# A change to a kernel

A Trainium2 kernel in Tile. Each change is traced through the code before it is run; then its result is given, and at the end why.

## The inputs

From the reference program:

~~~python
D_MODEL = 1024
BATCH = 1
SEQ = 512
DEPTH = 1
CTX_LEN = 256
GRID_W = 64
CHUNK = 128
ROWS_PER_CHUNK = CHUNK // GRID_W
EPS = 1e-6
SSD_HEAD_DIM = 64
SSD_HEADS = D_MODEL // SSD_HEAD_DIM
SSD_WIDTH = SSD_HEADS * SSD_HEAD_DIM
SSD_GROUPS = 4
SSD_STATE = 128
SSD_CONV = 3
DT_MIN = 0.001
DT_MAX = 0.1
GN = SSD_GROUPS * SSD_STATE
N_XBC = SSD_WIDTH + 2 * GN
N_SCAN = N_XBC + 2 * SSD_HEADS
MLP_WIDTH = D_MODEL
MLP_GROUP_DIM = 128
MLP_GROUPS = MLP_WIDTH // MLP_GROUP_DIM
N_IN = N_SCAN + SSD_WIDTH + 2 * MLP_WIDTH + 2 * D_MODEL
N_EXPERTS = 16
EXPERT_FF = D_MODEL
CAPACITY_FACTOR = 2
kernel_name = 'hybrid_ssd_gmlp_ecmoe_dit_prefix'
_first_inputs = setup_inputs
_narrow_inputs = setup_inputs
~~~

The reference program's inputs, by name, type and shape:

~~~text
x: float32 [1, 512, 1024]
c: float32 [1, 1024]
ctx: float32 [1, 256, 1024]
c_ctx: float32 [1024]
ada_w: float32 [1, 1024, 6144]
ada_b: float32 [1, 6144]
norm1_w: float32 [1, 1024]
norm2_w: float32 [1, 1024]
w_in: float32 [1, 1024, 7200]
conv_w: float32 [1, 3, 2048]
conv_b: float32 [1, 2048]
dt_bias: float32 [1, 2, 16]
a_log: float32 [1, 2, 16]
d_skip: float32 [1, 16]
ssd_norm_w: float32 [1, 1024]
sgu_ln_w: float32 [1, 1024]
sgu_ln_b: float32 [1, 1024]
w_s: float32 [1, 8, 128, 128]
b_s: float32 [1, 8, 128]
w_pa: float32 [1, 1024, 1024]
w_pb: float32 [1, 1024, 1024]
w_o: float32 [1, 1024, 1024]
router_w: float32 [1, 1024, 16]
w_gate: float32 [1, 16, 1024, 1024]
w_up: float32 [1, 16, 1024, 1024]
w_down: float32 [1, 16, 1024, 1024]
final_norm_w: float32 [1024]
~~~

## The kernel

This version passes the check below. Parts that the changes do not touch are left out, as marked.

~~~python
from contextlib import ExitStack, nullcontext
import concourse.bass as bass
import concourse.tile as tile
from concourse import mybir
from concourse._compat import with_exitstack
F32 = mybir.dt.float32
F32R = mybir.dt.float32r
BF = mybir.dt.bfloat16
I32 = mybir.dt.int32
I16 = mybir.dt.int16
AF = mybir.ActivationFunctionType
OP = mybir.AluOpType
PSUM = bass.MemoryType.PSUM
DRAM = bass.MemoryType.DRAM
EPS = 1e-6
GELU_C = 0.7978845608028654
GELU_K = 0.044715
NT = 4
NK = 8
NG = 4
NE = 16
NF = 7
NW = 6
AHEAD = 3
SEGB, RBB, EB, GQB = 2, 2, 2, 1
LAST = ((0, 512, 4), (512, 896, 4), (896, 1024, 4))
ONACT = (1, 3)
@with_exitstack
def tile_backbone(
    ctx: ExitStack,
    tc: tile.TileContext,
    x, c, ctx_tok, c_ctx, ada_w, ada_b, norm1_w, norm2_w, w_in, conv_w, conv_b, dt_bias, a_log,
    d_skip, ssd_norm_w, sgu_ln_w, sgu_ln_b, w_s, b_s, w_pa, w_pb, w_o, router_w,
    w_gate, w_up, w_down, final_norm_w, out,
):
    nc = tc.nc
    V, S, G, T = nc.vector, nc.scalar, nc.gpsimd, nc.tensor
    load = nc.sync.dma_start
    def dram(t, off, ap):
        return bass.AP(tensor=t.tensor, offset=t.offset + off, ap=ap)
    def row_bc(t, off=0, n=1024):
        return dram(t, off, [[0, 128], [1, n]])
    xr, outr = x.rearrange("b s d -> (b s) d"), out.rearrange("b s d -> (b s) d")
    cr = ctx_tok.rearrange("b s d -> (b s) d")
    W = w_in.rearrange("l k n -> (l k) n")
    ADA = ada_w.rearrange("l k n -> (l k) n")
    con = ctx.enter_context(tc.tile_pool(name="con", bufs=1))
    wp = ctx.enter_context(tc.tile_pool(name="wp", bufs=2))
    big = ctx.enter_context(tc.tile_pool(name="big", bufs=2))
    es_s = ExitStack()
    sp = es_s.enter_context(tc.tile_pool(name="sp", bufs=2))
    drp = ctx.enter_context(tc.tile_pool(name="drp", bufs=1, space=DRAM))
    es_mid, es_hl, es_xm, es_xmc = ExitStack(), ExitStack(), ExitStack(), ExitStack()
    mid = es_mid.enter_context(tc.tile_pool(name="mid", bufs=1, side="right"))
    hl = es_hl.enter_context(tc.tile_pool(name="hl", bufs=2, side="right"))
    xmp = es_xm.enter_context(tc.tile_pool(name="xmp", bufs=1, side="right"))
    xcp = es_xmc.enter_context(tc.tile_pool(name="xcp", bufs=1, side="right"))
    def wtile():
        return wp.tile([128, 2048], F32, name="w")
    def split(hi, lo, src, lo_eng=None):
        S.copy(hi, src)
        (lo_eng or V).tensor_sub(lo, src, hi.bitcast(F32))
    def wsplit(hi, lo, src, lo_eng=None):
        with tc.high_priority():
            split(hi, lo, src, lo_eng)
    jp = sp.tile([128, 128], I32, bufs=1)
    G.iota(jp, pattern=[[1, 128]], base=0, channel_multiplier=-1)
    ident = con.tile([128, 128], F32)
    V.tensor_scalar(ident, jp, 0.0, None, op0=OP.is_equal)
    vr = sp.tile([128, 128], F32, bufs=1)
    def rows(r0, t, off, n, way=nc.gpsimd):
        way.dma_start(vr[r0:r0 + n, :], dram(t, off, [[128, n], [1, 128]]))
    rows(0, c, 0, 8, nc.scalar)
    rows(8, c_ctx, 0, 8, nc.scalar)
    rows(16, norm1_w, 0, 8, nc.scalar)
    rows(24, ada_b, 0, 16, nc.scalar)
    xt = big.tile([128, NT, 1024], F32, name="F")
    for t in range(NT):
        load(xt[:, t, :], xr[t * 128:(t + 1) * 128, :])
    rows(40, conv_w, 0, 48)
    rows(88, conv_b, 0, 16)
# ... lines 82 to 84 left out
    CW, CB, SNW, LNW, LNB = 40, 88, 104, 112, 120
    le = sp.tile([128, 128], F32, bufs=1)
    ge = sp.tile([128, 128], F32, bufs=1)
    lt = sp.tile([128, 128], F32, bufs=1)
    gt = sp.tile([128, 128], F32, bufs=1)
    ones = mid.tile([128, 128], F32)
    identr = mid.tile([128, 128], F32R)
    V.tensor_scalar(le, jp, 0.0, None, op0=OP.is_ge)
    V.tensor_scalar(ge, jp, 0.0, None, op0=OP.is_le)
    V.tensor_scalar(gt, jp, 0.0, None, op0=OP.is_lt)
    V.tensor_scalar(lt, jp, 0.0, None, op0=OP.is_gt)
    V.tensor_scalar(identr, jp, 0.0, None, op0=OP.is_equal)
    G.memset(ones, 1.0)
    jm = sp.tile([128, 32], I32, bufs=1)
    G.iota(jm, pattern=[[1, 32]], base=128, channel_multiplier=-1)
    V.tensor_scalar(jm, jm, 31, None, op0=OP.bitwise_and)
    sel32 = con.tile([128, 32], F32)
    V.tensor_scalar(sel32, jm, 0.0, None, op0=OP.is_equal)
    i16 = con.tile([16, 16], BF)
    V.tensor_scalar(i16, jm[:16, :16], 0.0, None, op0=OP.is_equal)
    alog = sp.tile([128, 32], F32, bufs=1)
    nc.gpsimd.dma_start(alog, row_bc(a_log, 0, 32))
    dtb = sp.tile([128, 1], F32, bufs=1)
    G.memset(dtb, 0.0)
    nc.gpsimd.dma_start(dtb[0:32, :], dram(dt_bias, 0, [[1, 32], [1, 1]]))
    dsk = sp.tile([128, NK], F32, bufs=1)
    for s in range(2):
        nc.gpsimd.dma_start(dsk[64 * s:64 * s + 64, :], dram(d_skip, s, [[0, 64], [2, NK]]))
    def rsqrt(o, v, scr, n):
        a, y = scr
        V.tensor_scalar(a.bitcast(I32), v.bitcast(I32), 1, None, op0=OP.logical_shift_right)
        V.tensor_scalar(y.bitcast(I32), a.bitcast(I32), -1.0, float(0x5F3759DF), op0=OP.mult, op1=OP.add)
        V.tensor_mul(a, y, y)
        V.tensor_mul(a, a, v)
        V.scalar_tensor_tensor(a, a, -10.0 / 3, a, op0=OP.add, op1=OP.mult)
        V.scalar_tensor_tensor(y, a, 5.0, y, op0=OP.add, op1=OP.mult)
        V.tensor_mul(a, y, y)
        V.scalar_tensor_tensor(a, a, -0.5 * 0.375 ** 3, v, op0=OP.mult, op1=OP.mult)
        V.scalar_tensor_tensor(o, a, 1.5 * 0.375, y, op0=OP.add, op1=OP.mult)
    def conv(pl, pc, m, dl, dc):
        w0, w1, w2 = (hv[:, CW + 16 * k + m:CW + 16 * k + m + 1] for k in range(3))
        b = hv[:, CB + m:CB + m + 1]
        for p, k, d in ((pl, 512, dl), (pc, 256, dc)):
            if p is None:
                continue
            tm = sp.tile([128, 512], F32, name="tm")[:, :k]
            S.activation(tm, p, AF.Identity, bias=b, scale=w1)
            V.scalar_tensor_tensor(tm[:, 1:k], p[:, 0:k - 1], w0, tm[:, 1:k], op0=OP.mult, op1=OP.add)
            V.scalar_tensor_tensor(tm[:, 0:k - 1], p[:, 1:k], w2, tm[:, 0:k - 1], op0=OP.mult, op1=OP.add)
            S.activation(d, tm, AF.Tanh)
            V.scalar_tensor_tensor(d, d, 1.0, tm, op0=OP.add, op1=OP.mult)
    es_p = ExitStack()
    ps = es_p.enter_context(tc.tile_pool(name="ps", bufs=4, space=PSUM))
    def acc():
        return ps.tile([128, 512], F32, name="acc")
    def aux():
        return ps.tile([128, 512], F32, name="aux")
    with tc.tile_pool(name="st", bufs=2) as st:
        vc = mid.tile([128, 128], F32)
        hv = sp.tile([128, 128], F32, bufs=1)
        pv = aux()
        T.transpose(pv[:, :40], vr[:40, :], ident[:40, :40])
        V.tensor_copy(vc[:, :40], pv[:, :40])
        V.tensor_scalar(hv[:, :40], vc[:, :40], 0.5, None, op0=OP.mult)
        adc = sp.tile([128, NK], F32, bufs=1)
        V.tensor_scalar(adc, vc[:, 32:40], 1.0, None, op0=OP.add)
        scp = mid.tile([128, NK, 32], F32)
        V.memset(scp, 0.0)
        th = st.tile([128, 16], F32)
        S.activation(th, hv[:, 0:16], AF.Tanh)
        for s in range(2):
            V.scalar_tensor_tensor(scp[:, :, s], th[:, 8 * s:8 * s + 8], 1.0, hv[:, 8 * s:8 * s + 8],
                                   op0=OP.add, op1=OP.mult)
        aw, wr = {}, {}
        def load_ada(kt):
            aw[kt] = wtile() if kt % 2 else st.tile([128, 2048], F32, name="aw", bufs=1)
            a4 = aw[kt].rearrange("p (k s j) -> p k s j", k=NK, s=2)
            for s in range(2):
                load(a4[:, :, s, :], dram(ADA, s * 1024 + kt * 128, [[6144, 128], [6144 * 128, NK], [1, 128]]))
        def load_g0(kt):
            wr[kt] = st.tile([128, 512], F32, name="w0", bufs=AHEAD)
            r = slice(kt * 128, kt * 128 + 128)
            load(wr[kt][:, 0:256], W[r, 0:256])
            load(wr[kt][:, 256:384], W[r, 1024:1152])
            load(wr[kt][:, 384:512], W[r, 1536:1664])
        ct = st.tile([128, 4096], F32, bufs=1)
        load_ada(0)
        load_g0(0)
        for t in range(2):
            load(ct[:, t * 1024:(t + 1) * 1024], cr[t * 128:(t + 1) * 128, :])
        for kt in range(1, AHEAD):
            load_ada(kt)
            load_g0(kt)
        ss = st.tile([128, 6], F32)
        rr = st.tile([128, 6], F32)
        sc1 = st.tile([128, 6], F32)
        sc2 = st.tile([128, 6], F32)
        toks = [xt[:, t, :] for t in range(NT)] + [ct[:, t * 1024:(t + 1) * 1024] for t in range(2)]
        junk = st.tile([128, 1024], BF, bufs=1)
        for grp in ((0, 4), (4, 6)):
            sl = slice(*grp)
            for t in range(*grp):
                S.activation(junk, toks[t], AF.Square, accum_out=ss[:, t:t + 1])
            V.tensor_scalar(ss[:, sl], ss[:, sl], 1.0 / 1024, EPS, op0=OP.mult, op1=OP.add)
            rsqrt(rr[:, sl], ss[:, sl], (sc1[:, sl], sc2[:, sl]), 0)
            for t in range(*grp):
                if t in ONACT:
                    S.activation(toks[t], toks[t], AF.Copy, scale=rr[:, t:t + 1])
                else:
                    V.tensor_scalar(toks[t], toks[t], rr[:, t:t + 1], None, op0=OP.mult)
        mod = sp.tile([128, NK, 4], F32, bufs=1)
        def gemv(kt):
            a3 = aw[kt].rearrange("p (k n) -> p k n", k=NK)
            p = aux()
            for kk in range(NK):
                q = kk % 4
                T.matmul(p[32 * q:32 * q + 32, :256], scp[:, kk, :], a3[:, kk, :], start=kk < 4, stop=kk >= 4)
            ar = st.tile([128, 256], F32, name="ar")
            V.tensor_copy(ar, p[:, :256])
            p = aux()
            for s in range(2):
                T.matmul(p[:, 2 * s:2 * s + 2], ar[:, s * 128:(s + 1) * 128], sel32[:, 0:2], start=True, stop=True)
            V.tensor_scalar(mod[:, kt, 0:2], p[:, 0:2], vc[:, 24 + kt:25 + kt], None, op0=OP.add)
            V.tensor_scalar(mod[:, kt, 2:4], p[:, 2:4], adc[:, kt:kt + 1], vc[:, 16 + kt:17 + kt],
                            op0=OP.add, op1=OP.mult)
            if kt + AHEAD < NK:
                load_ada(kt + AHEAD)
        gemv(0)
        xT = big.tile([128, NK, 512], F32, name="F")
        cT = ct[:, 2048:].rearrange("p (k t) -> p k t", k=NK)
        for kt in range(NK):
            p = aux()
            for t in range(NT):
                T.transpose(p[:, t * 128:(t + 1) * 128], xt[:, t, kt * 128:(kt + 1) * 128], ident)
            S.copy(xT[:, kt, :], p)
        for k2 in range(NK // 2):
            p = aux()
            for j in range(2):
                for t in range(2):
                    T.transpose(p[:, (2 * j + t) * 128:(2 * j + t + 1) * 128],
                                ct[:, t * 1024 + (2 * k2 + j) * 128:t * 1024 + (2 * k2 + j + 1) * 128], ident)
            V.tensor_copy(cT[:, 2 * k2:2 * k2 + 2, :], p)
        xmh = xmp.tile([128, NK, 512], F32R, name="xmh")
        xml = xmp.tile([128, NK, 512], F32R, name="xml")
        xch = xcp.tile([128, NK, 256], F32R)
        xcl = xcp.tile([128, NK, 256], F32R)
        acc0 = [acc() for _ in range(4)]
        accc = [aux() for _ in range(2)]
        cslot = [accc[0][:, 0:256], accc[1][:, 0:256], accc[0][:, 256:512]]
        def modulate(kt):
            if kt + AHEAD < NK:
                load_g0(kt + AHEAD)
            wh = hl.tile([128, 1024], F32R, name="wh")[:, :512]
            wl = hl.tile([128, 1024], F32R, name="wl")[:, :512]
            split(wh, wl, wr[kt])
            V.tensor_scalar(xT[:, kt, :], xT[:, kt, :], mod[:, kt, 2:3], mod[:, kt, 0:1], op0=OP.mult, op1=OP.add)
            split(xmh[:, kt, :], xml[:, kt, :], xT[:, kt, :])
            V.tensor_scalar(cT[:, kt, :], cT[:, kt, :], mod[:, kt, 3:4], mod[:, kt, 1:2], op0=OP.mult, op1=OP.add)
            split(xch[:, kt, :], xcl[:, kt, :], cT[:, kt, :])
            return wh, wl
        def project0(kt, wh, wl):
            st_, sp_ = kt == 0, kt == NK - 1
            for b in range(4):
                bs = slice(b * 128, (b + 1) * 128)
                T.matmul(acc0[b], wh[:, bs], xmh[:, kt, :], start=st_, stop=False)
                T.matmul(acc0[b], wh[:, bs], xml[:, kt, :], start=False, stop=False)
                T.matmul(acc0[b], wl[:, bs], xmh[:, kt, :], start=False, stop=sp_)
            for b in range(3):
                bs = slice(b * 128, (b + 1) * 128)
                first = st_ and b < 2
                T.matmul(cslot[b], wh[:, bs], xch[:, kt, :], start=first, stop=False, skip_group_check=True)
                T.matmul(cslot[b], wh[:, bs], xcl[:, kt, :], start=False, stop=False, skip_group_check=True)
                T.matmul(cslot[b], wl[:, bs], xch[:, kt, :], start=False, stop=sp_, skip_group_check=True)
        pv = aux()
        T.transpose(pv[:, :128], vr, ident)
        V.tensor_copy(vc[:, 40:], pv[:, 40:128])
        V.tensor_scalar(hv[:, 40:], vc[:, 40:], 0.5, None, op0=OP.mult)
        gemv(1)
        nxt = modulate(0)
        for kt in range(NK):
            cur = nxt
            if kt + 2 < NK:
                gemv(kt + 2)
            if kt + 1 < NK:
                nxt = modulate(kt + 1)
            project0(kt, *cur)
        y = big.tile([128, NK, 512], F32, name="F")
        grp = {}
        def new_group(g):
            grp[g] = dict(
                BT=sp.tile([128, 512], F32, name="BT"), CT=sp.tile([128, 512], F32, name="CT"),
                xk=sp.tile([128, NT, 256], F32, name="xk"), bk=sp.tile([128, NT, 128], F32, name="bk"),
                xck=sp.tile([128, 2, 256], F32, name="xck"), bck=sp.tile([128, 2, 128], F32, name="bck"))
            return grp[g]
        def to_tokens(src, csrc, dst, cdst):
            p = aux()
            for t in range(NT):
                T.transpose(p[:, t * 128:(t + 1) * 128], src[:, t * 128:(t + 1) * 128], ident)
            S.copy(dst, p.rearrange("p (t n) -> p t n", t=NT))
            p = aux()
            for t in range(2):
                T.transpose(p[:, t * 128:(t + 1) * 128], csrc[:, t * 128:(t + 1) * 128], ident)
            V.tensor_copy(cdst, p[:, :256].rearrange("p (t n) -> p t n", t=2))
        def finish(g, kind, pl, pc):
            d = grp[g]
            m = (2 * g, 2 * g + 1, 8 + g, 12 + g)[kind]
            dl = (y[:, 2 * g, :], y[:, 2 * g + 1, :], d["BT"], d["CT"])[kind]
            cx = sp.tile([128, 256], F32, name="cx") if kind < 3 else None
            conv(pl, pc, m, dl, cx)
            if kind < 2:
                cs = slice(kind * 128, kind * 128 + 128)
                to_tokens(dl, cx, d["xk"][:, :, cs], d["xck"][:, :, cs])
            elif kind == 2:
                to_tokens(dl, cx, d["bk"], d["bck"])
        new_group(0)
        for b in range(4):
            finish(0, b, acc0[b], cslot[b] if b < 3 else None)
    es_d = ExitStack()
    sd = es_d.enter_context(tc.tile_pool(name="sd", bufs=2))
    def hl_tile(a, b):
        return [hl.tile([128, 1024], F32R, name=n)[:, :a * b].rearrange("p (a b) -> p a b", a=a) for n in ("wh", "wl")]
    def block(p, wh, wl, rh, rl):
        for kt in range(NK):
            T.matmul(p, wh[:, kt, :], rh[:, kt, :], start=kt == 0, stop=False)
            T.matmul(p, wh[:, kt, :], rl[:, kt, :], start=False, stop=False)
            T.matmul(p, wl[:, kt, :], rh[:, kt, :], start=False, stop=kt == NK - 1)
    def w_cols(src, c0, n):
        return dram(src, c0, [[src.shape[1], 128], [128 * src.shape[1], NK], [1, n]])
    scr = sd.tile([128, 2, 512], F32, name="seg", bufs=SEGB).rearrange("p a b -> p (a b)")
    dtw = scr[:, :256].rearrange("p (k n) -> p k n", k=NK)
    load(dtw, w_cols(W, 2048, 32))
    scr = sd.tile([128, 2, 512], F32, name="seg", bufs=SEGB).rearrange("p a b -> p (a b)")
    dth = scr[:, :768]
    for o, n, parts in ((0, 512, (xT,)), (512, 256, (xch.bitcast(F32), xcl.bitcast(F32)))):
        p = acc()[:, :n]
        ops = [(k, a) for k in (0, 4) for a in parts]
        for i, (k, a) in enumerate(ops):
            for q in range(4):
                T.matmul(p[32 * q:32 * q + 32, :], dtw[:, k + q, :], a[:, k + q, :],
                         start=i == 0, stop=i == len(ops) - 1)
        V.tensor_scalar(dth[:, o:o + n], p, dtb[:, 0:1], None, op0=OP.add)
    p = aux()
    for t in range(6):
        T.matmul(p[:, 32 * t:32 * t + 32], dth[:, 128 * t:128 * t + 128], sel32, start=True, stop=True)
    dt = sp.tile([128, 6, 32], F32, bufs=1)
    dA = sp.tile([128, 6, 32], F32, bufs=1)
    w2 = sp.tile([128, 6, 32], F32, bufs=1)
    cd = sp.tile([128, 6, 32], F32, bufs=1)
    cum = sp.tile([128, NT, 32], F32, bufs=1)
    scr = sd.tile([128, 2, 512], F32, name="seg", bufs=SEGB).rearrange("p a b -> p (a b)")
# ... lines 335 to 337 left out
    S.activation(db, db, AF.Exp, scale=-1.0)
    V.tensor_scalar(dc, db, 2.0, None, op0=OP.add)
# ... lines 340 to 345 left out
    V.scalar_tensor_tensor(de, de, 1.0, db, op0=OP.add, op1=OP.mult)
    V.tensor_scalar(da, da, 0.0, None, op0=OP.max)
    V.scalar_tensor_tensor(dt.rearrange("p t h -> p (t h)"), de, 2.0, da, op0=OP.mult, op1=OP.add)
    S.activation(alog, alog, AF.Exp)
    V.scalar_tensor_tensor(dA, dt, -1.0, alog[:, None, :].to_broadcast([128, 6, 32]), op0=OP.mult, op1=OP.mult)
    p = aux()
    pc3 = p[:, 0:128].rearrange("p (t h) -> p t h", h=32)
    pe3 = p[:, 128:320].rearrange("p (t h) -> p t h", h=32)
    for s, (cu, en) in enumerate(((le, gt), (ge, lt))):
        h = slice(16 * s, 16 * s + 16)
        T.matmul(pc3[:, :, h], cu, dA[:, 0:NT, h], start=True, stop=True)
        T.matmul(pe3[:, :, h], en, dA[:, :, h], start=True, stop=True)
    T.matmul(p[:, 320:512], ones, dA.rearrange("p t h -> p (t h)"), start=True, stop=True)
    V.tensor_copy(cum, pc3)
    S.activation(w2, pe3, AF.Exp)
    V.tensor_mul(w2, w2, dt)
    S.activation(cd, p[:, 320:512].rearrange("p (t h) -> p t h", h=32), AF.Exp)
    p = aux()
    for t in range(NT):
        T.transpose(p[:32, 128 * t:128 * t + 128], cum[:, t, :], ident)
    scr = sd.tile([128, 2, 512], F32, name="seg", bufs=SEGB)
    V.tensor_scalar(scr[:32, 0, :], p[:32, :], -1.0, None, op0=OP.mult)
    cumd = drp.tile([32, 512], F32)
    load(cumd, scr[:32, 0, :])
    def cum_rows(m):
        rf = sd.tile([128, 2, 512], F32, name="seg", bufs=SEGB)
        rb = sd.tile([128, 2, 512], F32, name="rb", bufs=RBB)
        for r, h in ((rf, 2 * m), (rb, 2 * m + 16)):
            a = cumd[h:h + 2, :]
            load(r, bass.AP(tensor=a.tensor, offset=a.offset, ap=[[0, 128], [512, 2], [1, 512]]))
        E = []
        for s in range(2):
            e = sd.tile([128, 512], F32, name=f"E{s}", bufs=EB)
            for hh in range(2):
                h = 16 * s + 2 * m + hh
                load(e[64 * hh:64 * hh + 64, :], cumd[h:h + 1, :].to_broadcast([64, 512]))
            E.append(e)
        return rf, rb, E
    nxt_rows = cum_rows(0)
    def bc4(a, n):
        return a[:, :, :, None].to_broadcast([128, a.shape[1], 4, n])
    def ssd_group(g):
        nonlocal nxt_rows
        d = grp[g]
        cb = aux()
        for t in range(NT):
            ts_ = slice(t * 128, t * 128 + 128)
            T.matmul(cb[:, ts_], d["BT"][:, ts_], d["CT"][:, ts_], start=True, stop=True)
        H = []
        for s in range(2):
            hs = slice(16 * s + 4 * g, 16 * s + 4 * g + 4)
            xw = sd.tile([128, NT, 256], F32, name="xw")
            G.tensor_mul(xw[:, 0:2].rearrange("p t (h q) -> p t h q", h=4),
                         d["xck"].rearrange("p t (h q) -> p t h q", h=4), bc4(w2[:, 4:6, hs], 64))
            p = aux().rearrange("p (t n) -> p t n", t=2)
            for t in range(2):
                T.matmul(p[:, t, :], d["bck"][:, t, :], xw[:, t, :], start=True, stop=True)
            hin = sd.tile([128, NT, 256], F32, name="hin")
            H.append(hin)
            def cdb(t):
                return cd[:, t, hs, None].to_broadcast([128, 4, 64])
            def h4(a):
                return a.rearrange("p (h q) -> p h q", h=4)
            i0, o0 = (0, 1) if s == 0 else (1, 0)
            first = 0 if s == 0 else 3
            V.tensor_mul(h4(hin[:, first, :]), h4(p[:, i0, :]), cdb(4 + o0))
            V.tensor_add(hin[:, first, :], hin[:, first, :], p[:, o0, :])
            xw = sd.tile([128, NT, 256], F32, name="xw")
            t0 = 0 if s == 0 else 1
            G.tensor_mul(xw[:, 0:3].rearrange("p t (h q) -> p t h q", h=4),
                         d["xk"][:, t0:t0 + 3].rearrange("p t (h q) -> p t h q", h=4), bc4(w2[:, t0:t0 + 3, hs], 64))
            order = (0, 1, 2) if s == 0 else (3, 2, 1)
            p = None
            for k, t in enumerate(order):
                if k != 1:
                    p = aux().rearrange("p (t n) -> p t n", t=2)
                j = k % 2 if k < 2 else 0
                T.matmul(p[:, k % 2, :], d["bk"][:, t, :], xw[:, t - t0, :], start=True, stop=True)
                if k == 0:
                    continue
                for kk in ((0, 1) if k == 1 else (2,)):
                    tt = order[kk]
                    nx = tt + 1 if s == 0 else tt - 1
                    V.tensor_mul(h4(hin[:, nx, :]), h4(hin[:, tt, :]), cdb(tt))
                    V.tensor_add(hin[:, nx, :], hin[:, nx, :], p[:, kk % 2, :])
            yield
        cbm = []
        for s, mask in enumerate((le, ge)):
            q = sd.tile([128, 512], F32, name=f"cb{s}", bufs=1)
            V.tensor_mul(q.rearrange("p (t i) -> p t i", t=NT), cb.rearrange("p (t i) -> p t i", t=NT),
                         mask[:, None, :].to_broadcast([128, NT, 128]))
            cbm.append(q)
        for b in range(2):
# ... lines 439 to 442 left out
            gq = sd.tile([128, 2, 512], F32, name="gq", bufs=GQB)
            for hh in range(2):
                h = 2 * m + hh
                for t in range(NT):
                    ts_ = slice(t * 128, t * 128 + 128)
                    a, q = seg[:, hh, ts_], gq[:, hh, ts_]
                    S.activation(a, a, AF.Identity, bias=cum[:, t, h:h + 1])
# ... lines 450 to 456 left out
            yield
            py = aux()
            for t in range(NT):
                ts_ = slice(t * 128, t * 128 + 128)
                for hh in range(2):
                    q = slice(64 * (2 * b + hh), 64 * (2 * b + hh) + 64)
                    T.matmul(py[64 * hh:64 * hh + 64, ts_], d["xk"][:, t, q], seg[:, hh, ts_], start=True, stop=True)
            V.scalar_tensor_tensor(y[:, m, :], y[:, m, :], dsk[:, m:m + 1], py, op0=OP.mult, op1=OP.add)
            for s in range(2):
                e = E[s]
                S.activation(e, e, AF.Exp, scale=-1.0)
                po = aux()
                for t in range(NT):
                    ts_ = slice(t * 128, t * 128 + 128)
                    T.matmul(po[:, ts_], H[s][:, t, 128 * b:128 * b + 128], d["CT"][:, ts_], start=True, stop=True)
                V.tensor_mul(e, e, po)
                G.tensor_add(y[:, m, :], y[:, m, :], e)
                yield
    def steps(gen, n):
        for _ in range(n):
            next(gen, None)
    def group_weights():
        for g in range(1, NG):
            for part in range(2):
                w = wtile().rearrange("p (k n) -> p k n", k=NK)
                if part == 0:
                    load(w, w_cols(W, 256 * g, 256))
                else:
                    load(w[:, :, 0:128], w_cols(W, 1024 + 128 * g, 128))
                    load(w[:, :, 128:256], w_cols(W, 1536 + 128 * g, 128))
                for b in range(2):
                    wh, wl = hl_tile(NK, 128)
                    wsplit(wh, wl, w[:, :, b * 128:(b + 1) * 128], G if part and b else None)
                    yield g, 2 * part + b, wh, wl
    def ahead(gen):
        cur = next(gen)
        for n in gen:
            yield cur
            cur = n
        yield cur
    scans = ssd_group(0)
    for g, kind, wh, wl in ahead(group_weights()):
# ... lines 499 to 508 left out
        if kind == 3:
            steps(scans, 99)
            scans = ssd_group(g)
    def token_major(src, n0, lh, ll, evac, wt=lambda nb: wtile()):
        def weights():
            for nb in range(4):
                w = wt(nb).rearrange("p (k n) -> p k n", k=NK)
                load(w, w_cols(src, n0 + 256 * nb, 256))
                for kh in range(2):
                    wh, wl = hl_tile(4, 256)
                    wsplit(wh, wl, w[:, 4 * kh:4 * kh + 4, :])
                    yield nb, kh, wh, wl
        for nb, kh, wh, wl in ahead(weights()):
            if kh == 0:
                pp = [acc()[:, :256] for _ in range(NT)]
            for t in range(NT):
                for k in range(4):
                    kt = 4 * kh + k
                    a = slice(128 * t, 128 * t + 128)
                    T.matmul(pp[t], lh[:, kt, a], wh[:, k, :], start=kt == 0, stop=False)
                    T.matmul(pp[t], ll[:, kt, a], wh[:, k, :], start=False, stop=False)
# ... lines 530 to 533 left out
    def gelu2(o, p, a):
        S.activation(a, p, AF.Square)
        V.tensor_scalar(a, a, GELU_C * GELU_K, GELU_C, op0=OP.mult, op1=OP.add)
        V.tensor_mul(a, a, p)
        S.activation(o, a, AF.Tanh)
        V.scalar_tensor_tensor(o, o, 1.0, p, op0=OP.add, op1=OP.mult)
    vt = big.tile([128, NT, 1024], F32, name="F")
    bn = sp.tile([128, NT, 2, 6], F32, bufs=1)
    def v_out(nb, t, p):
        a = sp.tile([128, 512], F32, name="tm")[:, :256]
        gelu2(vt[:, t, 256 * nb:256 * nb + 256], p, a)
        if nb % 2:
            V.bn_stats(bn[:, t, nb // 2, :], vt[:, t, 256 * nb - 256:256 * nb + 256])
    for _ in token_major(W, 4128, xmh, xml, v_out):
        steps(scans, 2)
    steps(scans, 99)
    mv = sp.tile([128, NT, 2], F32, bufs=1)
    r4 = sp.tile([128, 3, NT], F32, bufs=1)
    vv = sp.tile([128, NT], F32, bufs=1)
# ... lines 553 to 563 left out
    def expert_slots():
        while True:
            for _ in range(5):
                yield first()
            for _ in range(NW):
                yield etile()
            for _ in range(2):
                yield wtile()
            for _ in range(NF):
                yield ep.tile([128, 2048], F32, name="f", bufs=NF)
    def chunks(pr):
        if pr < NE // 2 - 1:
            return ((0, 512, 4), (512, 1024, 4))
        return LAST
    def expert_pieces():
        slots = expert_slots()
        for pr in range(NE // 2):
            cuts = [(m, 2 * i, 2, 0, 1024) for m in range(2) for i in range(4)]
            cuts += [(2, k, nk, c0, c1) for c0, c1, nk in chunks(pr) for k in range(0, NK, nk)]
            for m, k, nk, c0, c1 in cuts:
                for e in (2 * pr, 2 * pr + 1):
                    w = next(slots)
                    w = w[:, :nk * (c1 - c0)].rearrange("p (k n) -> p k n", k=nk)
                    load(w, dram(exw[m], (e * 1024 + k * 128) * 1024 + c0,
                                 [[1024, 128], [128 * 1024, nk], [1, c1 - c0]]))
                    yield w
    pieces = expert_pieces()
    queue = []
    def fetch(n):
        while len(queue) < n:
            w = next(pieces, None)
            if w is None:
                return
            queue.append(w)
    def piece():
        fetch(1)
        w = queue.pop(0)
        fetch(6 + NW + NF)
        return w
    e0 = ctx.enter_context(tc.tile_pool(name="e0", bufs=5))
    def first():
        return e0.tile([128, 2048], F32, name="e")
    tabs, sums, stage = first(), first(), first()
    es_g = ExitStack()
    gp = es_g.enter_context(tc.tile_pool(name="gp", bufs=2))
    def tmp(name, n=512):
        return gp.tile([128, 512], F32, name=name)[:, :n]
    def R(name):
        return gp.tile([128, NK, 512], F32R, name=name, bufs=1)
    def cols(src, c0):
        w = None
        for m in range(NK):
            if m % 2 == 0:
                w = wtile().rearrange("p (k n) -> p k n", k=NK)
                load(w, w_cols(src, c0 + 128 * m, 256))
            wh, wl = hl_tile(NK, 128)
            wsplit(wh, wl, w[:, :, 128 * (m % 2):128 * (m % 2) + 128])
            yield m, wh, wl
    modd = drp.tile([4, 1024], F32)
    def modulation(i):
        a = sums[:, :1024]
        for k in range(NK):
            w = stage[:, 1024 * (k % 2):1024 * (k % 2) + 1024]
            load(w, dram(ADA, k * 128 * 6144 + 1024 * i, [[6144, 128], [1, 1024]]))
            sc = scp[:, k, 0:1]
            if k == 0:
                V.tensor_scalar(a, w, sc, None, op0=OP.mult)
            else:
                V.scalar_tensor_tensor(a, w, sc, a, op0=OP.mult, op1=OP.add)
            yield
        b = sums[:, 1024:]
        load(b[0:1, :], dram(ada_b, 1024 * i, [[0, 1], [1, 1024]]))
        V.tensor_add(a[0:1, :], a[0:1, :], b[0:1, :])
        p = aux()[:, :256]
        for k in range(4):
            T.matmul(p[32 * k:32 * k + 32, :], ones[:, 0:32], a[:, 256 * k:256 * k + 256], start=True, stop=True)
        S.copy(b[:, 256:512], p)
        for k in range(4):
            load(modd[i - 2:i - 1, 256 * k:256 * k + 256], b[32 * k:32 * k + 1, 256:512])
    def modulations():
        for i in (2, 3, 4, 5):
            yield from modulation(i)
    mods = modulations()
    wsr = stage[:, :1024].rearrange("p (k n) -> p k n", k=NK)
    load(wsr, dram(w_s, 0, [[128, 128], [128 * 128, NK], [1, 128]]))
    bsb = tabs[:, :1024].rearrange("p (k n) -> p k n", k=NK)
    load(bsb.rearrange("p k n -> p (k n)"), row_bc(b_s))
    wst = tabs[:, 1024:].rearrange("p (k n) -> p k n", k=NK)
    fetch(2)
    for h in range(2):
        p = aux()
        hs = slice(4 * h, 4 * h + 4)
        for k in range(4):
            T.transpose(p[:, 128 * k:128 * k + 128], wsr[:, 4 * h + k, :], ident)
        S.copy(wst[:, hs, :], p.rearrange("p (k n) -> p k n", k=4))
        p = aux()
        T.matmul(p, ones, wst[:, hs, :].rearrange("p k n -> p (k n)"), start=True, stop=True)
        for k in range(4):
            m = 4 * h + k
            V.scalar_tensor_tensor(bsb[:, m, :], p[:, 128 * k:128 * k + 128], vc[:, LNB + m:LNB + m + 1],
                                   bsb[:, m, :], op0=OP.mult, op1=OP.add)
    sgh, sgl = R("rh"), R("rl")
    for m, wh, wl in ahead(cols(W, 3104)):
# ... lines 667 to 669 left out
        gelu2(ut, pu, tmp("t0"))
        pm = aux()
        for t in range(NT):
            T.matmul(pm[:, 128 * t:128 * t + 128], vt[:, t, 128 * m:128 * m + 128], wst[:, m, :],
                     start=True, stop=True)
        a = tmp("t0")
        V.scalar_tensor_tensor(a.rearrange("p (t i) -> p t i", t=NT), pm.rearrange("p (t i) -> p t i", t=NT),
                               vc[:, LNW + m:LNW + m + 1], bsb[:, m, None, :].to_broadcast([128, NT, 128]),
                               op0=OP.mult, op1=OP.add)
        V.scalar_tensor_tensor(a, a, 0.5, ut, op0=OP.mult, op1=OP.mult)
        split(sgh[:, m, :], sgl[:, m, :], a)
        steps(mods, 1)
    mb = big.tile([128, NK, 512], F32, name="F")
    def pairs(ga_, wa):
        for (m, gh, gl), w in zip(ga_, wa):
            yield m, True, gh, gl
            yield m, False, w[1], w[2]
    for m, is_gate, wh, wl in ahead(pairs(cols(W, 6176), cols(w_pb.rearrange("l k n -> (l k) n"), 0))):
        p = acc()
        if is_gate:
            block(p, wh, wl, xmh, xml)
            tb = tmp("t0")
            S.activation(tb, p, AF.Tanh, scale=0.5)
        else:
            block(p, wh, wl, sgh, sgl)
            V.scalar_tensor_tensor(mb[:, m, :], tb, 1.0, p, op0=OP.add, op1=OP.mult)
        steps(mods, 1)
    ga = gp.tile([128, NK, 512], F32, bufs=1)
    for m, wh, wl in ahead(cols(W, 2080)):
# ... lines 699 to 701 left out
        S.activation(a, pz, AF.Tanh, scale=0.5)
# ... lines 703 to 705 left out
        if m % 2 == 0:
            S.activation(b, y[:, m, :], AF.Square)
        else:
            S.activation(a, y[:, m, :], AF.Square)
            G.tensor_add(b, b, a)
        steps(mods, 2)
    steps(mods, 99)
    fetch(5)
    pss = aux()
    for g in range(NG):
        T.matmul(pss[32 * g:32 * g + 32, :], ones[:, 0:32], ga[:, 4 + g, :], start=True, stop=True)
    va, r0, r1, r2 = tmp("t0"), tmp("t1"), tmp("t2"), tmp("t0")
    V.tensor_scalar(va, pss, 1.0 / 256, 4 * EPS, op0=OP.mult, op1=OP.add)
    rsqrt(r2, va, (r0, r1), 512)
    rh = gp.tile([128, 512], F32R, bufs=1)
    rl = gp.tile([128, 512], F32R, bufs=1)
    split(rh, rl, r2)
    for m, wh, wl in ahead(cols(W, 5152)):
# ... lines 724 to 727 left out
    for g in range(NG):
        p = aux()
        one = identr[:, 32 * g:32 * g + 1].to_broadcast([128, 128])
        T.matmul(p, one, rh, start=True, stop=False)
        T.matmul(p, one, rl, start=False, stop=True)
        for m in (2 * g, 2 * g + 1):
            a = tmp("t0")
            V.scalar_tensor_tensor(a, y[:, m, :], vc[:, SNW + m:SNW + m + 1], p, op0=OP.mult, op1=OP.mult)
            split(sdh[:, m, :], sdl[:, m, :], a)
    x2 = big.tile([128, NT, 1024], F32, name="F")
    for t in range(NT):
        load(x2[:, t, :], xr[t * 128:(t + 1) * 128, :])
    mgh = xmp.tile([128, NK, 512], F32R, name="xmh")
    mgl = xmp.tile([128, NK, 512], F32R, name="xml")
    for m, wh, wl in ahead(cols(w_pa.rearrange("l k n -> (l k) n"), 0)):
# ... lines 743 to 749 left out
    rp = ctx.enter_context(tc.tile_pool(name="rp", bufs=1))
    ew = ctx.enter_context(tc.tile_pool(name="ew", bufs=NW))
    def etile():
        return ew.tile([128, 2048], F32, name="e")
    def half(name, n=512):
        return rp.tile([128, 512], F32, name=name)[:, :n]
    def full(name, bufs=1):
        return rp.tile([128, 1024], F32, name=name, bufs=bufs)
    g1b = full("m0")
    load(g1b, modd[0:1, :].to_broadcast([128, 1024]))
    V.tensor_scalar(g1b, g1b, 0.5, None, op0=OP.mult)
    mrow = half("t1")[:32, :128]
    load(mrow[0:16, :], modd[1:3, :].rearrange("a (k n) -> (a k) n", n=128))
    for k, a in enumerate((norm2_w, final_norm_w)):
        load(mrow[16 + 8 * k:24 + 8 * k, :], dram(a, 0, [[128, 8], [1, 128]]))
    mcol = rp.tile([128, 32], F32, bufs=1)
    rw = mid.tile([128, 256], F32, name="rw").rearrange("p (k n) -> p k n", k=NK)
    V.memset(rw, 0.0)
    load(rw[:, :, 0:16], dram(router_w, 0, [[16, 128], [128 * 16, NK], [1, 16]]))
    rwl = rp.tile([128, 2, 16], F32, bufs=1)
    lshift = rp.tile([128, 16], F32, bufs=1)
    def router_weights():
        p = aux()
        T.transpose(p[:, 0:32], mrow, ident[:32, :32])
        V.tensor_copy(mcol, p[:, 0:32])
        V.scalar_tensor_tensor(mcol[:, 8:16], mcol[:, 8:16], 1.0, mcol[:, 16:24], op0=OP.add, op1=OP.mult)
    def router_shift():
        p = aux()
        for k in range(NK):
            g = slice(32 * (k % 4), 32 * (k % 4) + 32)
            T.matmul(p[g, 0:1], rw[:, k, :], mcol[:, k:k + 1], start=k < 4, stop=k > 3)
        a = half("t0", 1)
        V.tensor_copy(a, p[:, 0:1])
        p = aux()
        T.matmul(p[:, 0:16], a.to_broadcast([128, 128]), sel32[:, 0:16], start=True, stop=True)
        V.tensor_copy(lshift, p[:, 0:16])
        V.tensor_mul(rw, rw, mcol[:, 8:16, None].to_broadcast([128, NK, 32]))
    places = rp.tile([128, 64], I16, bufs=1)
    G.iota(places, pattern=[[1, 64]], base=1, channel_multiplier=0)
    h = big.tile([128, NT, 1024], F32, name="F")
    ssq = rp.tile([128, NT, 4], F32, bufs=1)
    def residual(nb, t, p):
        cs = slice(256 * nb, 256 * nb + 256)
        a = half("t0", 256)
        V.tensor_mul(a, p, g1b[:, cs])
        V.tensor_add(h[:, t, cs], a, x2[:, t, cs])
        S.activation(a, h[:, t, cs], AF.Square, accum_out=ssq[:, t, nb:nb + 1])
    pl, pt = aux(), aux()
    def logits(nb):
        at = full("m1").rearrange("p (k n) -> p k n", k=2)
# ... lines 800 to 821 left out
    for i, _ in enumerate(token_major(w_o.rearrange("l k n -> (l k) n"), 0, mgh, mgl, residual)):
# ... lines 823 to 839 left out
    ep = ctx.enter_context(tc.tile_pool(name="ep", bufs=2, side="right"))
    fetch(7 + NW + NF)
    aff = rp.tile([128, NT, 16], F32, name="aff")
    rst = rp.tile([128, 8, NT], F32, name="rst")
    q = [rst[:, k, :] for k in range(8)]
    V.tensor_reduce(q[0], ssq, axis=mybir.AxisListType.X, op=OP.add)
# ... lines 846 to 850 left out
    def bc16(a):
        return a[:, :, None].to_broadcast([128, NT, 16])
    V.tensor_reduce(q[4], aff, axis=mybir.AxisListType.X, op=OP.max)
    V.tensor_sub(aff, aff, bc16(q[4]))
    S.activation(aff, aff, AF.Exp)
    V.tensor_reduce(q[5], aff, axis=mybir.AxisListType.X, op=OP.add)
# ... lines 857 to 874 left out
    pw = ctx.enter_context(tc.tile_pool(name="pw", bufs=2, space=PSUM))
    g2k = full("m0")
    load(g2k, modd[3:4, :].to_broadcast([128, 1024]))
    def pick(ks):
        ot = ep.tile([128, NT, 128], F32, name="ot", bufs=1)
        V.tensor_tensor(ot.rearrange("p t (e s) -> p t e s", e=2), ks[:, :, :, None].to_broadcast([128, NT, 2, 64]),
                        places[:, None, None, :].to_broadcast([128, NT, 2, 64]), op=OP.is_equal)
        return ot
    p = pw.tile([128, 512], F32, name="pd")
# ... lines 884 to 895 left out
    V.tensor_scalar(chosen, work, 0.0, None, op0=OP.is_lt)
    V.tensor_tensor_scan(count, chosen, chosen, 0.0, op0=OP.add, op1=OP.max)
    slott = rp.tile([128, NT, 16], F32, bufs=1)
    def places_of():
        p = pw.tile([128, 512], F32, name="pd")
        for k, a in enumerate((chosen, count)):
            for t in range(NT):
                T.matmul(p[:, 64 * k + 16 * t:64 * k + 16 * t + 16], a[:, 128 * t:128 * t + 128], i16,
                         start=True, stop=True)
        st_ = slott.rearrange("p t e -> p (t e)")
        S.copy(st_, p[:, :64])
        V.tensor_mul(st_, st_, p[:, 64:128])
    def route(pr, ot):
        p = pw.tile([128, 512], F32, name="x")
        for t in range(NT):
            T.matmul(p[:, 0:2], ot[:, t, :], aff[:, t, 2 * pr:2 * pr + 2], start=t == 0, stop=t == NT - 1)
        gi = ep.tile([128, 1], F32, name="gi")
        for e in range(2):
            V.tensor_scalar(gi[64 * e:64 * e + 64, :], p[64 * e:64 * e + 64, e:e + 1], 0.5, None, op0=OP.mult)
        p = pw.tile([128, 512], F32, name="x")
        for t in range(NT):
            T.transpose(p[:, 128 * t:128 * t + 128], ot[:, t, :], ident)
        oh = ep.tile([128, 512], F32R if pr == NE // 2 - 1 else F32, name="ot", bufs=1)
        S.copy(oh, p)
        return oh, gi
    def channels(xt_, ot, ks):
        p = pw.tile([128, 512], F32, name="x")
        for j, k in enumerate(ks):
            o = p[:, 128 * j:128 * j + 128]
            for t in range(NT):
                T.matmul(o, x2[:, t, 128 * k:128 * k + 128], ot[:, t, :], start=t == 0, stop=t == NT - 1)
            S.activation(xt_[:, k, :], o, AF.Identity, scale=mcol[:, 8 + k:9 + k], bias=mcol[:, k:k + 1])
    def tokens():
        return full("m1").rearrange("p (k n) -> p k n", k=NK)
    def project(name, op, ready=None):
        p = pw.tile([128, 2, 512], F32, name=name, bufs=1)
# ... lines 932 to 942 left out
    fin = rp.tile([128, 8, NT], F32, name="rst")
    q = [fin[:, k, :] for k in range(8)]
    def ready(kp):
        if kp == 3:
            places_of()
        channels(xg, ot, (2 * kp, 2 * kp + 1))
    for pr in range(NE // 2):
# ... lines 950 to 953 left out
        for hf in range(2):
# ... lines 955 to 958 left out
        for hf in range(2):
            b = gs[hf]
            V.tensor_mul(b, b, pu[:, hf, :])
            p = pw.tile([128, 512], F32, name="x")
# ... lines 963 to 965 left out
        def down(c0, c1, nk, behind=None):
            pd = pw.tile([128, 512], F32, name="pd", bufs=2)[:, :c1 - c0]
            for k0 in range(0, NK, nk):
                w = [piece() for _ in range(2)]
                with tc.issue_after(behind.ins) if behind and (k0 or c0 > 512) else nullcontext():
                    for k in range(nk):
                        kt = k0 + k
                        for e in range(2):
                            T.matmul(pd[64 * e:64 * e + 64, :], ht[:, kt, 64 * e:64 * e + 64], w[e][:, k, :],
                                     start=kt == 0, stop=kt == NK - 1)
            return pd
        def evac(name, c0, c1, pd):
            a = half(name, c1 - c0)
            V.scalar_tensor_tensor(a, pd, gi[:, 0:1], g2k[:, c0:c1], op0=OP.mult, op1=OP.mult)
            return a
        def scatter(c0, c1, a):
            for t in range(NT):
                p = pw.tile([128, 512], F32, name="x")[:, :c1 - c0]
                T.matmul(p, oh[:, 128 * t:128 * t + 128], a, start=True, stop=True)
                V.tensor_add(h[:, t, c0:c1], h[:, t, c0:c1], p)
        def banks(i):
            if i == len(LAST) - 1:
                p = pw.tile([128, 512], F32, name="x").rearrange("p (t n) -> p t n", t=NT)
                return [p[:, t, :] for t in range(NT)]
            pp = [pw.tile([128, 2, 512], F32, name=n, bufs=1) for n in ("pg", "pu")]
            return [pp[t // 2][:, t % 2, :] for t in range(NT)]
# ... lines 992 to 1008 left out
        if last:
            (a0, a1, ak), (b0, b1, bk), (c0, c1, ck) = LAST
            junk = [ep.tile([128, 2048], F32, name="f", bufs=NF) for _ in range(2)]
            def halves(a):
                n = a.shape[1]
                y2 = ep.tile([128, 2048], F32R, name="f", bufs=NF)
                split(y2[:, :n], y2[:, n:2 * n], a)
                return y2[:, :n], y2[:, n:2 * n]
# ... lines 1017 to 1034 left out
    fnw = pw.tile([128, 2, 512], F32, name="pg", bufs=1)
# ... lines 1036 to 1041 left out
        for hf in range(2):
# ... lines 1043 to 1045 left out
_INS = ['x', 'c', 'ctx', 'c_ctx', 'ada_w', 'ada_b', 'norm1_w', 'norm2_w', 'w_in', 'conv_w', 'conv_b', 'dt_bias',
        'a_log', 'd_skip', 'ssd_norm_w', 'sgu_ln_w', 'sgu_ln_b', 'w_s', 'b_s', 'w_pa', 'w_pb', 'w_o', 'router_w',
        'w_gate', 'w_up', 'w_down', 'final_norm_w']
_OUTS = [((1, 512, 1024), 'float32')]
def kernel(**inputs):
# ... lines 1051 to 1057 left out
    for name in _INS:
        a = _np.ascontiguousarray(inputs[name])
        arrays[f"in_{name}_dram"] = a
        args.append(nc.dram_tensor(f"in_{name}_dram", a.shape, _mybir.dt.from_np(a.dtype), kind="ExternalInput").ap())
    for i, (shape, dtype) in enumerate(_OUTS):
        dt = _mybir.dt.from_np(_np.dtype(dtype))
        args.append(nc.dram_tensor(f"out_{i}_dram", shape, dt, kind="ExternalOutput").ap())
# ... lines 1065 to 1070 left out
~~~

## The check

Each version is built for the chip and then run in the instruction-level simulator with its race detector on. The run must end, and the outputs must be finite and agree with the reference within bounds. A version can fail by a data race, a semaphore race, a deadlock, NaN or inf, wrong values, a read of memory that it has not written, or a refusal by the build. The simulator fills memory that was never written with NaN and refuses most reads of bytes that still belong to an earlier tile. Tile gives a tile its slot at its first write; tiles of one tag take their slots in the order in which the code first writes them, while other ready work may be reordered; a deadlock over slots is found when the kernel is built. The race detector takes semaphore waits and drains, with what follows from them, as order. Queue order serves between TensorE's matmuls and transposes, except in the row-tile case below; on another engine it does not order a compute instruction's write after an earlier compute instruction's read, whatever the distance. It also counts as data races, when nothing orders them, two engines on one PSUM bank and 32-partition quadrant, reads included; two matmuls from different row tiles of one tiling mode into one bank and quadrant; and two Pool instructions in which different Q7 cores both read or both write the same 16 partitions, the cores being counted from each operand's start partition. A wait on an engine's compute instruction covers its earlier compute instructions. Most reads of SBUF or PSUM bytes last written under another tensor's name are refused, padding included.

## Change 1, to the kernel above

~~~diff
--- before.py
+++ after.py
@@ -22,6 +22,7 @@
 NF = 7
 NW = 6
 AHEAD = 3
+HALF = NK // 2
 SEGB, RBB, EB, GQB = 2, 2, 2, 1
 LAST = ((0, 512, 4), (512, 896, 4), (896, 1024, 4))
 ONACT = (1, 3)
@@ -156,11 +157,11 @@
             V.scalar_tensor_tensor(scp[:, :, s], th[:, 8 * s:8 * s + 8], 1.0, hv[:, 8 * s:8 * s + 8],
                                    op0=OP.add, op1=OP.mult)
         aw, wr = {}, {}
-        def load_ada(kt):
-            aw[kt] = wtile() if kt % 2 else st.tile([128, 2048], F32, name="aw", bufs=1)
-            a4 = aw[kt].rearrange("p (k s j) -> p k s j", k=NK, s=2)
-            for s in range(2):
-                load(a4[:, :, s, :], dram(ADA, s * 1024 + kt * 128, [[6144, 128], [6144 * 128, NK], [1, 128]]))
+        def load_ada(hf, i):
+            aw[hf, i] = wtile() if (HALF * hf + i) % 3 else st.tile([128, 2048], F32, name="aw", bufs=1)
+            a = aw[hf, i].rearrange("p (k s n) -> p k s n", k=2, s=2)
+            for kk in range(2):
+                load(a[:, kk], dram(ADA, (2 * i + kk) * 128 * 6144 + 512 * hf, [[6144, 128], [1024, 2], [1, 512]]))
         def load_g0(kt):
             wr[kt] = st.tile([128, 512], F32, name="w0", bufs=AHEAD)
             r = slice(kt * 128, kt * 128 + 128)
@@ -168,13 +169,15 @@
             load(wr[kt][:, 256:384], W[r, 1024:1152])
             load(wr[kt][:, 384:512], W[r, 1536:1664])
         ct = st.tile([128, 4096], F32, bufs=1)
-        load_ada(0)
+        for i in range(HALF):
+            load_ada(0, i)
         load_g0(0)
         for t in range(2):
             load(ct[:, t * 1024:(t + 1) * 1024], cr[t * 128:(t + 1) * 128, :])
         for kt in range(1, AHEAD):
-            load_ada(kt)
             load_g0(kt)
+        for i in range(HALF):
+            load_ada(1, i)
         ss = st.tile([128, 6], F32)
         rr = st.tile([128, 6], F32)
         sc1 = st.tile([128, 6], F32)
@@ -193,30 +196,41 @@
                 else:
                     V.tensor_scalar(toks[t], toks[t], rr[:, t:t + 1], None, op0=OP.mult)
         mod = sp.tile([128, NK, 4], F32, bufs=1)
-        def gemv(kt):
-            a3 = aw[kt].rearrange("p (k n) -> p k n", k=NK)
-            p = aux()
-            for kk in range(NK):
-                q = kk % 4
-                T.matmul(p[32 * q:32 * q + 32, :256], scp[:, kk, :], a3[:, kk, :], start=kk < 4, stop=kk >= 4)
-            ar = st.tile([128, 256], F32, name="ar")
-            V.tensor_copy(ar, p[:, :256])
-            p = aux()
+        def rows_of(hf, p, first, end):
+            for i in range(first, end):
+                a = aw[hf, i].rearrange("p (k s n) -> p k s n", k=2, s=2)
+                for s in range(2):
+                    for kk in range(2):
+                        q = 64 * s + 32 * kk
+                        T.matmul(p[q:q + 32, :], scp[:, 2 * i + kk, :], a[:, kk, s, :], start=i == 0, stop=i == HALF - 1)
+        def columns(hf, p):
+            ar = st.tile([128, 512], F32, name="ar", bufs=1)
+            V.tensor_copy(ar, p)
+            p = [aux()[:, :2 * HALF].rearrange("p (k r) -> p k r", k=HALF) for _ in range(2)]
             for s in range(2):
-                T.matmul(p[:, 2 * s:2 * s + 2], ar[:, s * 128:(s + 1) * 128], sel32[:, 0:2], start=True, stop=True)
-            V.tensor_scalar(mod[:, kt, 0:2], p[:, 0:2], vc[:, 24 + kt:25 + kt], None, op0=OP.add)
-            V.tensor_scalar(mod[:, kt, 2:4], p[:, 2:4], adc[:, kt:kt + 1], vc[:, 16 + kt:17 + kt],
-                            op0=OP.add, op1=OP.mult)
-            if kt + AHEAD < NK:
-                load_ada(kt + AHEAD)
-        gemv(0)
+                g = slice(64 * s, 64 * s + 64)
+                for k in range(HALF):
+                    T.matmul(p[s][:, k, :], ar[g, k * 128:(k + 1) * 128], sel32[g, 0:2], start=True, stop=True)
+            ks = slice(HALF * hf, HALF * hf + HALF)
+            def both(a):
+                return a[:, ks, None].to_broadcast([128, HALF, 2])
+            V.tensor_add(mod[:, ks, 0:2], p[0], both(vc[:, 24:32]))
+            V.tensor_add(mod[:, ks, 2:4], p[1], both(adc))
+            V.tensor_mul(mod[:, ks, 2:4], mod[:, ks, 2:4], both(vc[:, 16:24]))
+        pm = aux()
+        rows_of(0, pm, 0, 2)
         xT = big.tile([128, NK, 512], F32, name="F")
         cT = ct[:, 2048:].rearrange("p (k t) -> p k t", k=NK)
         for kt in range(NK):
             p = aux()
             for t in range(NT):
                 T.transpose(p[:, t * 128:(t + 1) * 128], xt[:, t, kt * 128:(kt + 1) * 128], ident)
-            S.copy(xT[:, kt, :], p)
+            if kt % 2:
+                V.tensor_copy(xT[:, kt, :], p)
+            else:
+                S.copy(xT[:, kt, :], p)
+        rows_of(0, pm, 2, HALF)
+        columns(0, pm)
         for k2 in range(NK // 2):
             p = aux()
             for j in range(2):
@@ -231,17 +245,18 @@
         acc0 = [acc() for _ in range(4)]
         accc = [aux() for _ in range(2)]
         cslot = [accc[0][:, 0:256], accc[1][:, 0:256], accc[0][:, 256:512]]
+        kept = [st.tile([128, 1024], F32R, name=f"k{k}", bufs=1) for k in range(HALF)]
         def modulate(kt):
             if kt + AHEAD < NK:
                 load_g0(kt + AHEAD)
-            wh = hl.tile([128, 1024], F32R, name="wh")[:, :512]
-            wl = hl.tile([128, 1024], F32R, name="wl")[:, :512]
+            wh, wl = kept[kt % HALF][:, :512], kept[kt % HALF][:, 512:]
+            V.tensor_scalar(xT[:, kt, :], xT[:, kt, :], mod[:, kt, 2:3], mod[:, kt, 0:1], op0=OP.mult, op1=OP.add)
             split(wh, wl, wr[kt])
-            V.tensor_scalar(xT[:, kt, :], xT[:, kt, :], mod[:, kt, 2:3], mod[:, kt, 0:1], op0=OP.mult, op1=OP.add)
             split(xmh[:, kt, :], xml[:, kt, :], xT[:, kt, :])
+            return wh, wl
+        def modulate_ctx(kt):
             V.tensor_scalar(cT[:, kt, :], cT[:, kt, :], mod[:, kt, 3:4], mod[:, kt, 1:2], op0=OP.mult, op1=OP.add)
             split(xch[:, kt, :], xcl[:, kt, :], cT[:, kt, :])
-            return wh, wl
         def project0(kt, wh, wl):
             st_, sp_ = kt == 0, kt == NK - 1
             for b in range(4):
@@ -249,25 +264,32 @@
                 T.matmul(acc0[b], wh[:, bs], xmh[:, kt, :], start=st_, stop=False)
                 T.matmul(acc0[b], wh[:, bs], xml[:, kt, :], start=False, stop=False)
                 T.matmul(acc0[b], wl[:, bs], xmh[:, kt, :], start=False, stop=sp_)
+        def project0_ctx(kt, wh, wl):
+            st_, sp_ = kt == 0, kt == NK - 1
             for b in range(3):
                 bs = slice(b * 128, (b + 1) * 128)
                 first = st_ and b < 2
                 T.matmul(cslot[b], wh[:, bs], xch[:, kt, :], start=first, stop=False, skip_group_check=True)
                 T.matmul(cslot[b], wh[:, bs], xcl[:, kt, :], start=False, stop=False, skip_group_check=True)
                 T.matmul(cslot[b], wl[:, bs], xch[:, kt, :], start=False, stop=sp_, skip_group_check=True)
+        parts = [modulate(kt) for kt in range(HALF)]
+        for kt in range(HALF):
+            project0(kt, *parts[kt])
         pv = aux()
         T.transpose(pv[:, :128], vr, ident)
         V.tensor_copy(vc[:, 40:], pv[:, 40:128])
         V.tensor_scalar(hv[:, 40:], vc[:, 40:], 0.5, None, op0=OP.mult)
-        gemv(1)
-        nxt = modulate(0)
-        for kt in range(NK):
-            cur = nxt
-            if kt + 2 < NK:
-                gemv(kt + 2)
-            if kt + 1 < NK:
-                nxt = modulate(kt + 1)
-            project0(kt, *cur)
+        for kt in range(HALF):
+            modulate_ctx(kt)
+            project0_ctx(kt, *parts[kt])
+        pm = aux()
+        rows_of(1, pm, 0, HALF)
+        columns(1, pm)
+        for kt in range(HALF, NK):
+            part = modulate(kt)
+            modulate_ctx(kt)
+            project0(kt, *part)
+            project0_ctx(kt, *part)
         y = big.tile([128, NK, 512], F32, name="F")
         grp = {}
         def new_group(g):
~~~

### Trace

1. The hunks in order.
- `HALF = NK // 2` = 4.
- `load_ada(hf, i)`: eight tiles, tag `aw` (bufs 1) or `w` (bufs 2) by `(4*hf+i) % 3`, layout k=2, s=2, n=512.
- All `load_ada` calls move ahead; `load_g0(0..2)` keep their order.
- `gemv` becomes `rows_of` (tag `aux`, four quadrants, 512 columns) and `columns` (`ar` [128,512] bufs 1, two `aux` tiles, K=64 matmuls, `mod` four kt at a time). The `xT` copies alternate between ScalarE and VectorE.
- `kept`: four F32R [128,1024] tiles in `st` replace `hl` here; `modulate_ctx` is split off.
- `project0_ctx` is split off; kt 0..3 run in two passes, kt 4..7 in one loop.

2. Does the new load fetch the same weights? `a[:, kk]` is [128,2,512] and the source is `[[6144,128],[1024,2],[1,512]]` at `(2*i+kk)*128*6144 + 512*hf`. hf=0, i=0, kk=1 gives rows 128..255, columns 0..511 and 1024..1535. hf=1, i=3, kk=1 gives rows 896..1023, columns 512..1023 and 1536..2047. So s=0 is the shift block, s=1 the scale block, and hf selects kt 4hf..4hf+3. The two DMAs fill all 2048 columns of the tile.

3. `rows_of`. `q = 64*s + 32*kk` takes 0, 32, 64, 96. Quadrant (s,kk) accumulates `scp[:, 2*i+kk, :]` against `a[:, kk, s, :]` over i=0..3, with `start=i == 0` and `stop=i == HALF - 1`. Can one start spoil another group? The Trainium skill ("PSUM — Partial Sum Buffer") states that a first matmul clears bits in its bank only on the quadrants it writes, and that groups in different quadrants are independent. The output is 512 fp32, one bank. K=128, so these are column tiles of one row tile. The group stays open over the eight `xT` transposes, which write other live `aux` tiles and hence other banks. All 128×512 elements are written before `V.tensor_copy(ar, p)`, with zeros from the `scp` memset.

4. `columns`. `sel32[p, j]` is 1 where p ≡ j mod 32. For s=0, `ar[0:64]` against `sel32[0:64, 0:2]` adds rows j and 32+j, the even-k and odd-k partial sums. s=1 does the same with rows 64+j and 96+j. Both operands start at partition 64s. The two s values are different row tiles: do they share a bank? `p = [aux()... for _ in range(2)]` gives each its own live tile. A reused bank is handed over only after its earlier tile's reader has finished. Columns 0..7 of each tile are all written, and only those are read.

5. `mod` values. `p[0] + vc[:, 24+kt]` equals the old shift. `(p[1] + adc[:, kt]) * vc[:, 16+kt]` equals the old scale. `ks` indexes the 8-wide slices as 0:4, then 4:8. Each VectorE op has at most one PSUM input, and the SBUF inputs start at partition 0. `vc[:, :40]` and `adc` are written before. `mod[:, 0:4]` precedes `modulate(0..3)` and `mod[:, 4:8]` precedes kt=4. The add and multiply on `mod[:, ks, 2:4]` are a tracked dependency within one tile.

6. Weight slots. With j = 4hf+i: `aw` takes j=0, 3, 6; `w` takes j=1, 2, 4, 5, 7.
- j=3 needs j=0 read by `rows_of(0, pm, 0, 2)`, which needs `scp`, j=0 and j=1.
- j=4 needs j=1; j=5 needs j=2; j=6 needs j=3, all read by `rows_of(0, ...)`.
- j=7 needs j=4 read by `rows_of(1, ...)` at i=0.

Does j=7 block `load_g0(3)`, written later on the same queue and needed by `modulate(3)` before `rows_of(1)`? The tags differ (`w` against `w0`). Tile orders first writes within a tag and may move other ready work ahead, so `load_g0(3)` need not sit behind j=7. As data, `wr[3]` needs only the split of `wr[0]`. No cycle forms.

7. `w0` (3 slots): `wr[4]`, `wr[5]`, `wr[6]` take the slots of `wr[1]`, `wr[2]`, `wr[3]`, freed in `modulate(1..3)`. `wr[7]` needs the split of `wr[4]` into `kept[0]`, which follows `project0_ctx(0)`. That call depends on no later load.

8. `aux` (4 slots), in order of first write: `pv`; `pm` held while eight transposes rotate in three slots; `p[0]`, `p[1]`; four `cT` tiles; second `pv`; `accc[0]`, `accc[1]`, held to `finish`; second `pm` as third. `pm` is released by the copy into `ar`, which the `columns` matmuls need anyway. Then `p[0]` and `p[1]` bring the count to exactly four, and both are freed by the `tensor_add` lines. `acc0` uses the four `acc` slots. The peak equals `bufs`.

9. `kept`. `kept[0]` is written at kt=0, read by `project0(0)` and `project0_ctx(0)`, and rewritten at kt=4 after both in program order; `kept[3]` likewise at kt=7. It is one tile under one name, so Tile places the write-after-read wait. The starts keep their order: `cslot[0]` and `cslot[1]` start at kt=0, and `cslot[2]` overwrites columns whose bits the first start cleared. The alternating `xT` copies each read their own bank. The moved `hv[:, 40:]` write still precedes `conv`.

10. SBUF while `st` is open, bytes per partition, small tiles rounded to 32.
- `con` 672, `wp` 16384, `big` 32768, `mid` 3584, `hl` 16384, `xmp` 32768, `xcp` 16384.
- `sp`, printed tiles: `jp`, `vr`, `hv`, `cum` 2048; masks 2048; `tm`, `BT`, `CT`, `bk`, `xck` 20480; `xk` 8192; `bck`, `cx` 4096; `dt`, `dA`, `w2`, `cd` 3072; small ones 800. Sum 40736.
- `st`: `aw` 8192, `w0` 6144, `ct` 16384, `junk` 2048, `ar` 2048, `th` 128, four statistics 256, `kept` 16384. Sum 51584.

The total is 211264. The Trainium skill ("SBUF — State Buffer") gives about 208 KiB usable, so about 1,500 remain. As a cross-check, `sd` later stands in the same place with 49152 printed bytes, a total of 208832 in the passing version; the new peak is 2432 above it. Lines are left out where further `sp` tiles could be declared, and they are not counted.

11. Weighing. Steps 2 to 5 find the values unchanged apart from summation order, and steps 6 to 8 find no slot cycle. The riskiest new access is the pair of K=64 row-tile matmuls in `columns`, closed by `p = [aux()... for _ in range(2)]`. The remaining possible fault is a refusal for SBUF space, where the printed lines fit by under 2 KiB; a build deadlock around j=7 ranks below it. The version is expected to pass.

Verdict before the run: it passes the check (chance of passing: 73 in 100).

### Result

The version passed the check. It also gave the right result on a Trainium2 chip.

## Why change 1 passed

A near version failed with a data race:

~~~text
PsumBankConflict: PSUM bank conflict (core 0): PE WRITE(aux_292) and the earlier PE WRITE(aux_292) both use PSUM bank 0, partitions 0-31, and nothing orders them: the earlier instruction is PE instruction #50 and engine PE is only synchronized with PE instructions through #49. PSUM collision: two Tensor Engine matmuls from different row tiles (stationary operands at SBUF partitions 0 and 64, tiling mode 64x128) write the same PSUM bank quadrant (partitions 0-127 and 0-127) without ordering. The PE array runs different row tiles of one tiling mode concurrently; on trn2 this is NRT error 1004 (PSUM_COLLISION) at 4 or more fp32 columns per matmul and silently wrong sums at 1-2 columns.
[cut]
~~~

From that version to this one:

~~~diff
--- before.py
+++ after.py
@@ -207,14 +207,14 @@
             ar = st.tile([128, 512], F32, name="ar", bufs=1)
             V.tensor_copy(ar, p)
-            p = aux()[:, :4 * HALF].rearrange("p (k s r) -> p k s r", k=HALF, s=2)
-            for k in range(HALF):
-                for s in range(2):
-                    g = slice(64 * s, 64 * s + 64)
-                    T.matmul(p[:, k, s, :], ar[g, k * 128:(k + 1) * 128], sel32[g, 0:2], start=True, stop=True)
+            p = [aux()[:, :2 * HALF].rearrange("p (k r) -> p k r", k=HALF) for _ in range(2)]
+            for s in range(2):
+                g = slice(64 * s, 64 * s + 64)
+                for k in range(HALF):
+                    T.matmul(p[s][:, k, :], ar[g, k * 128:(k + 1) * 128], sel32[g, 0:2], start=True, stop=True)
             ks = slice(HALF * hf, HALF * hf + HALF)
             def both(a):
                 return a[:, ks, None].to_broadcast([128, HALF, 2])
-            V.tensor_add(mod[:, ks, 0:2], p[:, :, 0, :], both(vc[:, 24:32]))
-            V.tensor_add(mod[:, ks, 2:4], p[:, :, 1, :], both(adc))
+            V.tensor_add(mod[:, ks, 0:2], p[0], both(vc[:, 24:32]))
+            V.tensor_add(mod[:, ks, 2:4], p[1], both(adc))
             V.tensor_mul(mod[:, ks, 2:4], mod[:, ks, 2:4], both(vc[:, 16:24]))
         pm = aux()
~~~

The most fragile place is `columns`, which the change adds. Its matmuls take `ar[g, k * 128:(k + 1) * 128]` with `g = slice(64 * s, 64 * s + 64)` as the stationary operand. So s=0 and s=1 are different row tiles, and both write all 128 PSUM partitions.

The deciding rule is stated in the near version's message: matmuls from different row tiles of one tiling mode must not write one bank quadrant without ordering. The Trainium skill ("PSUM — Partial Sum Buffer") agrees and reports silently wrong sums at 1-2 columns. These outputs are 2 columns wide, so on a chip wrong sums are the likely harm (not run).

The near version put both halves in one tile, `p = aux()[:, :4 * HALF]`, written as `p[:, k, s, :]`. Its message names two PE writes to the same tile `aux_292` in bank 0, with stationary operands at partitions 0 and 64 in mode 64x128. These are the s=0 and s=1 matmuls of `columns`: their stationary operands `ar[g, ...]` span 64 partitions from 0 and from 64, and the diff between the two versions changes only these matmuls, their PSUM tile and its two readers. Disjoint columns did not help.

The passing version uses `p = [aux()[:, :2 * HALF]... for _ in range(2)]`. The two tiles are live together, so each row tile has its own bank. The original `gemv` read all 128 partitions of `ar` and had one row tile.

The trace in hindsight. Step 4 decided it: it saw two row tiles in `columns` and closed the risk with the two separate `aux()` tiles, the lines whose absence fails the near version.

Step 10 rested on left-out lines: its 211264 bytes against about 208 KiB count only printed tiles. Step 6 rested on Tile moving `load_g0(3)` ahead of the j=7 weight load. The successful build settles both doubts, space and slot deadlock. It also settles the `aux` peak of four live tiles in step 8.

To carry over. When a change splits a matmul's contraction into partition halves (operands starting at 0 and 64), check that each row tile writes its own live PSUM tile. Disjoint columns of one bank and quadrant are not enough.
